# Transformer layer: two gated FFNs around attention and spatial gating mix

A Trainium2 kernel in Tile, and a series of changes to it. Each change is traced through the code, then its result is given.

The kernel keeps the activations `x` transposed in SBUF and multiplies them with weights streamed by the sync queue into `raw` tiles, each split into a high and a low F32R part so that three matmuls give nearly fp32 products. `ffn` runs gate, up and down GEMMs chunk by chunk, and `mix` runs the projections, attention, a spatial gating branch and the output GEMMs. While the main code issues GEMMs, `tick` adds up an estimate of their time and advances side generators such as `mixing` and `rstat`, so the small attention and norm work is interleaved in code order. Evacuations that need a norm factor are deferred until `holder["R"]` exists. Tile derives the waits from the tiles that instructions read and write; dictionary keys such as `S["u"]` only steer where in the code a side step lands.

## The inputs

The reference program's inputs, by name, type and shape:

~~~text
x_prompt: float32 [1, 512, 1024]
x_sample: float32 [8, 4, 1024]
cache_k_win: float32 [1, 8, 128, 2, 64]
cache_v_win: float32 [1, 8, 128, 2, 64]
norm_ffn1: float32 [1, 1024]
ffn1_gate: float32 [1, 1024, 2816]
ffn1_up: float32 [1, 1024, 2816]
ffn1_down: float32 [1, 2816, 1024]
norm_mix: float32 [1, 1024]
w_in: float32 [1, 1024, 1792]
attn_sinks: float32 [1, 8]
gmlp_v_norm: float32 [1, 512]
gmlp_w_s: float32 [1, 8, 128, 128]
gmlp_b_s: float32 [1, 8, 128]
norm_attn_out: float32 [1, 512]
norm_gmlp_out: float32 [1, 512]
w_out: float32 [1, 1024, 1024]
norm_ffn2: float32 [1, 1024]
ffn2_gate: float32 [1, 1024, 2816]
ffn2_up: float32 [1, 1024, 2816]
ffn2_down: float32 [1, 2816, 1024]
norm_final: float32 [1024]
~~~

## The kernel

This version passes the check below. Parts that the changes do not touch are left out, as marked.

~~~python
import numpy as np
import concourse.bass as bass
import concourse.tile as tile
from concourse import mybir
F32 = mybir.dt.float32
F32R = mybir.dt.float32r
AF = mybir.ActivationFunctionType
ALU = mybir.AluOpType
PSUM = bass.MemoryType.PSUM
D = 1024
ND = 8
DFF = 2816
NF = 22
NP = 512
NSMP = 32
NT = NP + NSMP
HT = NT // 2
EPS = 1e-6
CHUNKS = {1: [(0, 4), (4, 6), (10, 6), (16, 6)], 2: [(0, 6), (6, 6), (12, 6), (18, 4)]}
P_MM = 113.4
RAW_BUFS = 4
W_BUFS = 5
class Prog:
    def __init__(self, tc, a):
        self.tc = tc
        self.nc = tc.nc
        self.a = a
        self.side = []
        self.credit = 0.0
        self.n3 = 0
        self.deferred = []
    def tick(self, ns):
        self.credit += ns
        while self.side and self.credit >= self.side[0][1]:
            self.credit = 0.0
            self._advance()
    def _advance(self):
        g = self.side[0][0]
        try:
            self.side[0][1] = next(g)
        except StopIteration:
            self.side.pop(0)
    def drain(self):
        while self.side:
            self._advance()
        self.credit = 0.0
    def add_side(self, gen, first=0.0):
        if not self.side:
            self.credit = 0.0
        self.side.append([gen, first])
    def defer(self, holder, fn):
        self.deferred.append(fn)
        self.flush(holder, 2)
    def flush(self, holder, keep=0):
        while self.deferred and ("R" in holder or len(self.deferred) > keep):
            if "R" not in holder:
                self.drain()
            self.deferred.pop(0)()
    def stream(self, units):
        self.units = units
        self.pieces = []
        for ui, (ap, nk) in enumerate(units):
            for c in range(2):
                self.pieces.append((ui, c, nk))
        self.raw = {}
        self.w = {}
        self.next_load = 0
        self.next_hi = 0
        self.next_lo = 0
        self.late = {}
    def load_one(self, parts=1, between=None):
# ... lines 72 to 78 left out
        t = self.p_raw.tile([128, 1024], F32, tag="raw", name=f"raw{i}")
        w = nk * 128 // parts
        for j in range(parts):
            self.nc.sync.dma_start(out=t[:, j * w:(j + 1) * w], in_=self.units[ui][0][:, c, j * w:(j + 1) * w])
            if between:
                between(j)
        self.raw[i] = t
    def conv_part(self, i, j, parts):
        w = self.pieces[i][2] * 128 // parts
        s = slice(j * w, (j + 1) * w)
        h, l = self.w[i]
        self.nc.scalar.activation(h[:, s], self.raw[i][:, s], AF.Copy)
        self.nc.vector.tensor_tensor(l[:, s], self.raw[i][:, s], h[:, s], op=ALU.subtract)
    def conv_hi(self, parts=1, now=True):
# ... lines 93 to 97 left out
        h = self.p_w.tile([128, 1024], F32R, tag="wh", name=f"wh{i}")
        if not now:
            self.w[i] = [h, self.p_w.tile([128, 1024], F32R, tag="wl", name=f"wl{i}")]
            return
        for j in range(parts):
            self.nc.scalar.activation(h[:, j * w:(j + 1) * w], self.raw[i][:, j * w:(j + 1) * w], AF.Copy)
        self.w[i] = [h, None]
    def conv_lo(self, parts=1):
        i = self.next_lo
# ... lines 107 to 110 left out
        l = self.p_w.tile([128, 1024], F32R, tag="wl", name=f"wl{i}")
# ... lines 112 to 117 left out
    def conv_step(self):
        self.conv_lo()
        self.conv_hi()
    def gemm_T(self, acc, piece, off, rhs_h, rhs_l, order, gs=(0, 1)):
        mm = self.nc.tensor.matmul
        wh, wl = self.w[piece]
        n = len(order)
        for i, k in enumerate(order):
# ... lines 126 to 128 left out
            for g in gs:
                mm(acc[:, g, :HT], wh[:, ws], h[:, g * HT:(g + 1) * HT], start=first, stop=False)
            for g in gs:
                mm(acc[:, g, :HT], wh[:, ws], l[:, g * HT:(g + 1) * HT], start=False, stop=False)
            for g in gs:
                mm(acc[:, g, :HT], wl[:, ws], h[:, g * HT:(g + 1) * HT], start=False, stop=last)
            self.tick(3 * len(gs) * P_MM)
    def acc(self, name, three=False):
        if three:
            self.n3 += 1
            if self.n3 % 3 == 0:
                return self.p_sp.tile([128, 2, 512], F32, tag="sp", name=name)
        return self.p_acc.tile([128, 2, 512], F32, tag="acc", name=name)
    @staticmethod
    def g2(ap):
        return ap.rearrange("p (g n) -> p g n", g=2)
    def rstat(self, ss, n, tag, holder, wait=2700.0):
        nc = self.nc
        pss = self.p_ms.tile([128, 8], F32, tag="tr", name=f"pss_{tag}")
        for s in range(5):
            t0 = min(s * 128, NT - 128)
            nc.tensor.matmul(pss[:, s:s + 1], ss[:, t0:t0 + 128], self.ones[:, 0:1], start=True, stop=True)
        nc.tensor.matmul(pss[0:32, 5:6], ss[:, NP:NT], self.ones[:, 0:1], start=True, stop=True)
        var = self.p_st.tile([128, 6], F32, tag="var", name=f"var_{tag}")
        rs = self.p_st.tile([128, 6], F32, tag="rs", name=f"rs_{tag}")
        nc.vector.memset(var[:, 5:6], 1.0)
        nc.vector.tensor_scalar(var[:, 0:5], pss[:, 0:5], 1.0 / n, EPS, op0=ALU.mult, op1=ALU.add)
        nc.vector.tensor_scalar(var[0:32, 5:6], pss[0:32, 5:6], 1.0 / n, EPS, op0=ALU.mult, op1=ALU.add)
        nc.gpsimd.tensor_tensor(rs, var, self.mhalf, op=ALU.pow)
        dg = self.p_st.tile([128, 5, 128], F32, tag="sq", name=f"dg_{tag}")
        nc.vector.tensor_tensor(dg, self.ident[:, None, :].to_broadcast([128, 5, 128]),
                                rs[:, 0:5][:, :, None].to_broadcast([128, 5, 128]), op=ALU.mult)
        holder["rs"] = rs
        yield wait
        b0 = self.p_ms.tile([128, 512], F32, tag="tr", name=f"rb0_{tag}")
        b1 = self.p_ms.tile([128, 512], F32, tag="po", name=f"rb1_{tag}")
        nc.tensor.matmul(b0, self.ones, dg[:, 0:4, :], start=True, stop=True)
        nc.tensor.matmul(b1[:, 0:128], self.ones, dg[:, 4, :], start=True, stop=True)
        R = self.p_st.tile([128, NT], F32, tag="R", name=f"R_{tag}")
        nc.scalar.copy(R[:, 0:NP], b0)
        nc.vector.tensor_copy(R[:, NP:NT], b1[:, 96:128])
        holder["R"] = R
    def sq_acc(self, x_ap, ss, first, tag, eng=None):
        nc = self.nc
        if first:
            nc.scalar.activation(ss, x_ap, AF.Square)
            return
        n = x_ap.shape[-1]
        sq = self.p_st.tile([128, 5, 128], F32, tag="sq", name=f"sq_{tag}")
        sq = sq.rearrange("p a b -> p (a b)")[:, 0:n]
        nc.scalar.activation(sq, x_ap, AF.Square)
        (eng or nc.vector).tensor_tensor(ss, ss, sq, op=ALU.add)
    def split_gain(self, x_ap, gcol, hi, lo):
        nc = self.nc
        nc.scalar.activation(hi, x_ap, AF.Copy, scale=gcol)
        nc.vector.scalar_tensor_tensor(out=lo, in0=x_ap, scalar=gcol, in1=hi, op0=ALU.mult, op1=ALU.subtract)
    def down(self, tag, ci, f0, nf, pc, H, post, final):
        nc = self.nc
        last = ci == 3
        def add_half(ad, m, gs):
            lo, hi = gs[0] * HT, gs[-1] * HT + HT
            xm = self.x[:, m, lo:hi]
            v = (lambda t: self.g2(t)) if len(gs) == 2 else (lambda t: t)
            src = ad[:, :, :HT] if len(gs) == 2 else ad[:, gs[0], :HT]
            nc.vector.scalar_tensor_tensor(out=v(xm), in0=src, scalar=0.5, in1=v(xm), op0=ALU.mult, op1=ALU.add)
        groups = [(0,), (1,)] if last and final else [(0, 1)]
        for gs in groups:
            for m in range(ND):
                p, off = (pc + m, 0) if nf > 4 else (pc + m // 2, (m % 2) * nf)
                ad = self.acc(f"ad{tag}_{ci}_{m}_{gs[0]}", True)
                self.gemm_T(ad, p, off, lambda k: H[f0 + k][0], lambda k: H[f0 + k][1], range(nf), gs)
                add_half(ad, m, gs)
                if last:
                    if final:
                        final(m, gs[0])
                    else:
                        post(m)
                if nf > 4 or m % 2:
                    self.conv_step()
    def ffn(self, tag, piece0, holder, post, final=None):
        nc = self.nc
        tc = self.tc
        chunks = CHUNKS[1 if tag == "a" else 2]
        with tc.tile_pool(name=f"h_{tag}", bufs=1) as p_h, tc.tile_pool(name=f"f_{tag}", bufs=2) as p_f:
            H = {}
            pc = piece0
            for ci, (f0, nf) in enumerate(chunks):
                for f in range(f0, f0 + nf):
                    ag = self.acc(f"ag{tag}_{f}", True)
                    self.gemm_T(ag, pc, 0, self.rh, self.rl, range(ND))
                    self.conv_step()
                    s = p_f.tile([128, NT], F32, tag="s", name=f"s{tag}_{f}")
                    def ev_gate(ag=ag, s=s):
                        nc.vector.tensor_tensor(self.g2(s), ag[:, :, :HT], self.g2(holder["R"]), op=ALU.mult)
                        nc.scalar.activation(s, s, AF.Silu)
                    self.defer(holder, ev_gate)
                    pc += 1
                    au = self.acc(f"au{tag}_{f}", True)
                    self.gemm_T(au, pc, 0, self.rh, self.rl, range(ND))
                    self.conv_step()
                    pc += 1
                    H[f] = (p_h.tile([128, NT], F32R, tag="hh", bufs=8, name=f"hh{tag}_{f}"),
                            p_h.tile([128, NT], F32R, tag="hl", bufs=8, name=f"hl{tag}_{f}"))
                    hp = p_f.tile([128, NT], F32, tag="hp", name=f"hp{tag}_{f}")
                    def ev_up(au=au, s=s, hp=hp, h=H[f]):
                        nc.vector.tensor_tensor(s, s, holder["R"], op=ALU.mult)
                        nc.vector.tensor_tensor(self.g2(hp), au[:, :, :HT], self.g2(s), op=ALU.mult)
                        nc.scalar.activation(h[0], hp, AF.Copy)
                        nc.vector.tensor_tensor(h[1], hp, h[0], op=ALU.subtract)
                    self.defer(holder, ev_up)
                self.flush(holder)
                self.down(tag, ci, f0, nf, pc, H, post, final)
                pc += ND if nf > 4 else ND // 2
        return pc
    def rh(self, k):
        return self.xh[:, self.xo[k], :]
    def rl(self, k):
        return self.xl[:, self.xo[k], :]
    def post_norm(self, gains, ss, tag, lag=0):
        def hi(m):
            self.nc.scalar.activation(self.rh(m), self.x[:, m, :], AF.Copy, scale=gains[:, m:m + 1])
            self.sq_acc(self.x[:, m, :], ss, m == 0, f"{tag}{m}", self.nc.gpsimd)
        def lo(m):
            self.nc.vector.scalar_tensor_tensor(out=self.rl(m), in0=self.x[:, m, :], scalar=gains[:, m:m + 1],
                                                in1=self.rh(m), op0=ALU.mult, op1=ALU.subtract)
        def f(m):
            hi(m)
            if m >= lag:
                lo(m - lag)
            if m == ND - 1:
                for i in range(ND - lag, ND):
                    lo(i)
        return f
    def mix(self, pc, hold):
# ... lines 263 to 269 left out
        with tc.tile_pool(name="mx", bufs=1) as pm, tc.tile_pool(name="mxr", bufs=2) as pr, scratch:
            pb = scratch.enter_context(tc.tile_pool(name="mxb", bufs=2))
            def big(name):
                return pb.tile([128, 2048], F32, tag="big", name=name)
# ... lines 274 to 277 left out
            qT = pm.tile([128, 4, NT], F32, name="qT")
            yT = qT
            qs = pm.tile([128, 2, 8, 4, 4], F32, name="qs")
            nc.gpsimd.memset(qs, 0.0)
            KH = pm.tile([128, 2, NP], F32R, name="KH")
            KL = pm.tile([128, NP], F32R, name="KL")
            Q = (self.xh, self.xl)
            kT = pm.tile([128, NT], F32, name="kT")
            vt = pm.tile([128, 4, 128], F32, name="vt")
            vs = pm.tile([32, 128], F32, name="vs")
            gv = pm.tile([128, 5, 512], F32, name="gv")
            u = pm.tile([128, 4, NT], F32, name="u")
            ssa = self.p_st.tile([128, NT], F32, tag="ss", bufs=1, name="ssa")
            def t544(name):
                return pr.tile([128, NT], F32, tag="t", bufs=4, name=name)
            S = {}
            def exps(so, mx, sink, nh, w, key):
                st = pr.tile([128, 5, 8], F32, tag="smst", bufs=2, name=f"st{key}")
                nm, es, sm, mm_, rd = (st[:, i, :nh] for i in range(5))
                nc.vector.tensor_tensor(mm_, mx, sink, op=ALU.max)
                nc.vector.tensor_scalar(nm, mm_, -1.0, None, op0=ALU.mult)
                nc.vector.tensor_tensor(es, sink, mm_, op=ALU.subtract)
                nc.scalar.activation(es, es, AF.Exp)
                for h in range(nh):
                    nc.scalar.activation(so[:, h, :w], so[:, h, :w], AF.Exp, bias=nm[:, h:h + 1],
                                         accum_out=sm[:, h:h + 1])
                return st
            def norms(so, st, nh, w):
                es, sm, rd = st[:, 1, :nh], st[:, 2, :nh], st[:, 4, :nh]
                nc.vector.tensor_tensor(sm, sm, es, op=ALU.add)
                nc.vector.reciprocal(rd, sm)
                for h in range(nh):
                    nc.vector.tensor_scalar(so[:, h, :w], so[:, h, :w], rd[:, h:h + 1], None, op0=ALU.mult)
            def scores(n, jp):
# ... lines 312 to 314 left out
                if jp == 0:
                    S[n] = (big(f"so{n}").rearrange("p (h s) -> p h s", h=8),
                            pr.tile([128, 8], F32, tag="mx", name=f"mx{n}"), w)
                so, mx, w = S[n]
                sp = self.p_sp.tile([128, 2, 512], F32, tag="sp", name=f"sp{n}_{jp}")
# ... lines 320 to 332 left out
            def probs(n):
                so, mx, w = S[n]
                S["st", n] = exps(so, mx, sinkb, 8, w, n)
            def pnorm(n):
                so, mx, w = S[n]
                norms(so, S["st", n], 8, w)
            def transp(n, kb, g):
                so, mx, w = S[n]
                tp = self.p_ms.tile([128, 512], F32, tag=("tr", "po")[g], name=f"tp{n}_{kb}_{g}")
                for j in range(4):
                    nc.tensor.transpose(tp[:, j * 128:(j + 1) * 128],
                                        so[:, g * 4 + j, kb * 128:(kb + 1) * 128], self.ident)
                t = t544(f"PT{n}_{kb}_{g}")[:, 0:512]
                nc.scalar.copy(t, tp)
                S["PT", n, kb, g] = t
            def pv(n):
                nkb = S[n][2] // 128
                po = self.p_ms.tile([128, 512], F32, tag="tr", name=f"po{n}")
                for kb in range(nkb):
                    for g in range(2):
                        mm(po[g * 64:(g + 1) * 64, :], vt[:, n - nkb + 1 + kb, g * 64:(g + 1) * 64],
                           S["PT", n, kb, g], start=(kb == 0), stop=(kb == nkb - 1))
                nc.vector.tensor_copy(yT[:, :, n * 128:(n + 1) * 128], po.rearrange("p (j q) -> p j q", j=4))
            def sample_scores1():
                sp = self.p_sp.tile([128, 2, 512], F32, tag="sp", name="sps")
                qsv = qs.rearrange("p g b j t -> p g b (j t)")
                for b in range(8):
                    mm(sp[:, 0, b * 32:(b + 1) * 32], kct[:, b, :], qsv[:, :, b, :], start=True, stop=True)
                sT = t544("sT")[:, 0:256].rearrange("p (g b k) -> p g b k", g=2, b=8)
                nc.scalar.copy(sT, sp[:, 0, 0:256].rearrange("p (b g k) -> p g b k", b=8, g=2))
                S["sT"] = sT.rearrange("p g b k -> p g (b k)")
            def sample_scores2():
                qsv = qs.rearrange("p g b j t -> p g (b j t)")
                sT = S["sT"]
                sr = self.p_sp.tile([128, 2, 512], F32, tag="sp", name="srow")
                for g in range(2):
                    gs = slice(g * 64, g * 64 + 64)
                    nc.tensor.transpose(sr[:, g, 0:128], sT[:, g, :], self.ident)
                    mm(sr[:, g, 128:160], qsv[gs, g, :], kT[gs, NP:NT], start=True, stop=True)
                so = t544("sos")[:, 0:320].rearrange("p (g k) -> p g k", g=2)
                mx = pr.tile([128, 8], F32, tag="mx", name="mxs")
                for g in range(2):
                    nc.vector.tensor_tensor_reduce(so[:, g, :], sr[:, g, 0:160], masks, scale=0.125,
                                                   scalar=-3.0e38, op0=ALU.add, op1=ALU.max,
                                                   accum_out=mx[:, g:g + 1])
                S["s"] = (so, exps(so, mx[:, 0:2], self.cols[:, 40:42], 2, 160, "s"))
            def sample_T():
                so, st = S["s"]
                norms(so, st, 2, 160)
                tp = self.p_ms.tile([128, 512], F32, tag="tr", name="tps")
                for g in range(2):
                    nc.tensor.transpose(tp[:, g * 128:(g + 1) * 128], so[:, g, 0:128], self.ident)
                    nc.tensor.transpose(tp[0:32, 256 + g * 128:256 + (g + 1) * 128], so[:, g, 128:160], self.ident)
                t = t544("PTs")
                nc.vector.tensor_copy(t[:, 0:256], tp[:, 0:256])
                nc.vector.tensor_copy(t[0:32, 256:512], tp[0:32, 256:512])
                S["sPT"] = t
            def sample_pv():
                t = S["sPT"]
                po = self.p_ms.tile([128, 512], F32, tag="po", name="pos")
                for g in range(2):
                    gs = slice(g * 64, g * 64 + 64)
                    mm(po[gs, 0:128], vs[:, gs], t[0:32, 256 + g * 128:384 + g * 128], start=True, stop=False)
                    for b in range(8):
                        mm(po[gs, b * 16:(b + 1) * 16], vc[:, b, gs], t[:, g * 128 + b * 16:g * 128 + (b + 1) * 16],
                           start=False, stop=(b == 7))
                nc.vector.tensor_copy(yT[:, :, NP:NT].rearrange("p j (b t) -> p j b t", b=8),
                                      po[:, 0:128].rearrange("p (b j t) -> p j b t", b=8, j=4))
            def k_out():
                tp = self.p_ms.tile([128, 512], F32, tag="po", name="tpk")
                nc.tensor.transpose(tp[:, 0:128], kT[:, 384:512], self.ident)
                nc.tensor.transpose(tp[0:32, 128:256], kT[:, NP:NT], self.ident)
                ko = t544("ko")[:, 0:256].rearrange("p (g k) -> p g k", g=2)
                nc.vector.tensor_copy(ko[:, 0, :], tp[:, 0:128])
                nc.vector.tensor_copy(ko[0:32, 1, :], tp[0:32, 128:256])
                nc.gpsimd.dma_start(out=a["kwp"], in_=ko[:, 0, :])
                for b in range(8):
                    nc.gpsimd.dma_start(out=a["kws"][b, 124:128, :], in_=ko[b * 4:(b + 1) * 4, 1, :])
            def v_out(part):
                vT = vt_["T"]
                if part == 0:
                    tp = self.p_ms.tile([128, 512], F32, tag="tr", name="tpv")
# ... lines 415 to 418 left out
                tp = self.p_ms.tile([128, 512], F32, tag="po", name="tpvs")
                nc.tensor.transpose(tp[0:32, 0:128], vT[:, NP:NT], self.ident)
                nc.vector.tensor_copy(vs, tp[0:32, 0:128])
                nc.gpsimd.dma_start(out=a["vwp"], in_=vt[:, 3, :])
                for b in range(8):
                    nc.gpsimd.dma_start(out=a["vws"][b, 124:128, :], in_=vs[b * 4:(b + 1) * 4, :])
            def y_split():
                for i in range(4):
                    g, hi, lo = self.cols[:, 32 + i:33 + i], self.xh[:, 8 + i, :], self.xl[:, 8 + i, :]
                    nc.vector.tensor_scalar(hi, yT[:, i, :], g, None, op0=ALU.mult)
                    nc.vector.scalar_tensor_tensor(out=lo, in0=yT[:, i, :], scalar=g, in1=hi, op0=ALU.mult,
                                                   op1=ALU.subtract)
            def gv_act():
                nc.gpsimd.memset(ssv, 1.0)
                for s in range(5):
                    tn = 128 if s < 4 else 32
                    nc.scalar.activation(gv[:tn, s, :], gv[:tn, s, :], AF.Gelu_apprx_tanh)
            def gv_sq():
                for s in range(5):
                    tn = 128 if s < 4 else 32
                    sqv = t544(f"sqv{s}")
                    nc.vector.tensor_tensor_reduce(sqv[:tn, 0:512], gv[:tn, s, :], gv[:tn, s, :], scale=1.0, scalar=0.0,
                                                   op0=ALU.mult, op1=ALU.add, accum_out=ssv[:tn, s:s + 1])
            def gv_norm():
                nc.gpsimd.tensor_scalar(ssv, ssv, 1.0 / 512, EPS, op0=ALU.mult, op1=ALU.add)
                nc.gpsimd.tensor_tensor(rv, ssv, self.mhalf, op=ALU.pow)
                for s in range(5):
                    tn = 128 if s < 4 else 32
                    nc.vector.tensor_scalar(gv[:tn, s, :], gv[:tn, s, :], rv[:tn, s:s + 1], None, op0=ALU.mult)
            def gv_out(wts):
                for s, tn, n in ((3, 128, "gvp"), (4, 32, "gvs")):
                    t = t544(n)[:, 0:512]
                    nc.gpsimd.tensor_tensor(t[:tn, :], gv[:tn, s, :], wts["gvg"][:tn, :], op=ALU.mult)
                    nc.gpsimd.dma_start(out=a[n], in_=t[:tn, :])
            def spatial_weights():
                t = big("sgw")
                w = {"gvg": t[:, 0:512], "wst": t[:, 512:1536].rearrange("p (h t) -> p h t", h=8),
                     "bst": t[:, 1536:2048].rearrange("p (i t) -> p i t", i=4),
                     "wss": rC[0:32, 0:256].rearrange("p (h t) -> p h t", h=8)}
                nc.sync.dma_start(out=w["gvg"], in_=a["gvg"].to_broadcast([128, 512]))
                nc.sync.dma_start(out=w["wst"], in_=a["wst"])
                nc.sync.dma_start(out=w["wss"], in_=a["wss"])
                for e in range(2):
                    nc.sync.dma_start(out=w["bst"][e * 64:(e + 1) * 64],
                                        in_=a["bs"][e:e + 1].to_broadcast([64, 4, 128]))
                for n, q in (("wst", 128), ("wss", 32)):
                    nc.gpsimd.affine_select(out=w[n], in_=w[n], pattern=[[0, 8], [1, q]], base=0,
                                            channel_multiplier=-1, compare_op=ALU.is_ge, fill=0.0)
                return w
            def spatial(w, i):
                mp = self.p_ms.tile([128, 512], F32, tag="tr", name=f"mp{i}")
                msp = self.p_ms.tile([128, 512], F32, tag="po", name=f"msp{i}")
                for c in range(4):
                    for e in range(2):
                        h = 2 * i + e
                        mm(mp[e * 64:(e + 1) * 64, c * 128:(c + 1) * 128], gv[:, c, h * 64:(h + 1) * 64],
                           w["wst"][:, h, :], start=True, stop=True)
                for e in range(2):
                    h = 2 * i + e
                    mm(msp[e * 64:(e + 1) * 64, 0:32], gv[0:32, 4, h * 64:(h + 1) * 64], w["wss"][:, h, :],
                       start=True, stop=True)
                gc = self.cols[:, 42 + i:43 + i]
                mt = kT
                nc.vector.scalar_tensor_tensor(out=mt[:, 0:NP].rearrange("p (c t) -> p c t", c=4),
                                               in0=mp.rearrange("p (c t) -> p c t", c=4), scalar=gc,
                                               in1=w["bst"][:, i:i + 1, :].to_broadcast([128, 4, 128]),
                                               op0=ALU.mult, op1=ALU.add)
                nc.vector.scalar_tensor_tensor(out=mt[:, NP:NT].rearrange("p (b t) -> p b t", b=8),
                                               in0=msp[:, 0:32].rearrange("p (b t) -> p b t", b=8), scalar=gc,
                                               in1=w["bst"][:, i:i + 1, 0:4].to_broadcast([128, 8, 4]),
                                               op0=ALU.mult, op1=ALU.add)
                nc.vector.tensor_tensor(u[:, i, :], u[:, i, :], mt, op=ALU.mult)
            def u_split(i, ssg):
                self.split_gain(u[:, i, :], self.cols[:, 36 + i:37 + i], self.xh[:, 4 + i, :], self.xl[:, 4 + i, :])
                self.sq_acc(u[:, i, :], ssg, i == 0, f"g{i}")
            def u_gelu(j):
                nc.scalar.activation(u[:, j, :], u[:, j, :], AF.Gelu_apprx_tanh)
            def mixing():
                sample_scores1()
                yield 600.0
                v_out(0)
                yield 500.0
                k_out()
                yield 500.0
# ... lines 503 to 520 left out
                for n in range(4):
# ... lines 522 to 533 left out
                    if n < 2:
# ... lines 535 to 539 left out
                        if n == 1:
                            gv_act()
                    else:
                        yield 2000.0
                    pnorm(n + 1)
                    if n == 2:
                        gv_norm()
                        for j in range(4):
                            if ("u", j) in S:
                                u_gelu(j)
                        S["gelu"] = 1
                    yield 1500.0
                spatial(w, 0)
                yield 500.0
                spatial(w, 1)
                yield 500.0
                pv(3)
                y_split()
                S["split"] = 1
                for i in range(4):
                    self.sq_acc(yT[:, i, :], ssa, i == 0, f"a{i}", nc.gpsimd)
                while "u" not in S:
                    yield 300.0
                yield 3000.0
                ssg = rS
                ra = self.rstat(ssa, 512, "a", hold_a)
                next(ra)
                u_split(0, ssg)
                u_split(1, ssg)
                yield 2700.0
                for _ in ra:
                    pass
                yield 1500.0
                for i in (2, 3):
                    spatial(w, i)
                    u_split(i, ssg)
                    yield 1500.0
                S["spatial"] = 1
                yield 2000.0
                gv_out(w)
                yield from self.rstat(ssg, 512, "g", hold_g)
            ssv = pm.tile([128, 6], F32, name="ssv")
            rv = pm.tile([128, 6], F32, name="rv")
            hold_a = {}
            hold_g = {}
            CR, SR = rC, rS
            pend = []
            vt_ = {}
            kq = [("k", 0), ("q", 0), ("q", 1), ("q", 2), ("q", 3), ("v", 0)]
            def ev_z(i, kind, j, ac):
                R = hold["R"]
                if i == 0:
                    nc.vector.tensor_tensor(CR, rC, R, op=ALU.mult)
                    nc.vector.tensor_tensor(SR, rS, R, op=ALU.mult)
                if kind == "v":
                    vT = vt_["T"] = t544("vT")
                    nc.vector.tensor_tensor(g2(vT), ac[:, :, :HT], g2(R), op=ALU.mult)
                    split_z(*pend.pop())
                    return
                rot = t544(f"rot{i}")
                for b in range(4):
                    nc.scalar.copy(g2(rot[b * 32:(b + 1) * 32, :]), ac[(b ^ 1) * 32:(b ^ 1) * 32 + 32, :, :HT])
                if pend:
                    split_z(*pend.pop())
                zc = kT if kind == "k" else t544(f"zc{i}")
                nc.vector.tensor_tensor(g2(zc), ac[:, :, :HT], g2(CR), op=ALU.mult)
                nc.vector.tensor_tensor(rot, rot, SR, op=ALU.mult)
                nc.vector.tensor_tensor(zc, zc, rot, op=ALU.add)
                pend.append((kind, j, zc))
            def split_z(kind, j, dst):
                for g in range(2):
                    own, oth = (slice(0, 64), slice(64, 128)) if g == 0 else (slice(64, 128), slice(0, 64))
                    src = dst[own, 0:NP]
                    if kind == "k":
                        nc.scalar.copy(KH[own, g, :], src)
                        nc.scalar.copy(KH[oth, g, :], src)
                        nc.vector.tensor_tensor(KL[own, :], src, KH[own, g, :], op=ALU.subtract)
                    else:
                        qq = Q[g][:, 8 + j, 0:NP]
                        nc.scalar.copy(qq[own, :], src)
                        nc.vector.tensor_tensor(qq[oth, :], src, qq[own, :], op=ALU.subtract)
                        nc.vector.tensor_copy(qs[own, g, :, j, :],
                                              dst[own, NP:NT].rearrange("p (b t) -> p b t", b=8))
            for i, (kind, j) in enumerate(kq):
                ac = self.acc(f"z{kind}{j}", True)
                self.gemm_T(ac, pc, 0, self.rh, self.rl, range(ND))
                pc += 1
# ... lines 627 to 629 left out
            R = hold["R"]
            rs = hold["rs"]
            def tok_gemm(out, s, p):
                t0, tn = s * 128, (128 if s < 4 else 32)
                for k in range(ND):
                    wh, wl = self.w[p + k // 4]
                    ws = slice((k % 4) * 256, (k % 4) * 256 + 256)
                    oo = out[:tn, 0, 0:256]
                    xh, xl = self.xh[:, k, t0:t0 + tn], self.xl[:, k, t0:t0 + tn]
                    mm(oo, xh, wh[:, ws], start=(k == 0), stop=False)
                    mm(oo, xh, wl[:, ws], start=False, stop=False)
                    mm(oo, xl, wh[:, ws], start=False, stop=(k == ND - 1))
                    self.tick(3 * 107.0)
            self.add_side(mixing(), 4000.0)
            for gh in range(2):
                for s in range(5):
                    ac = self.acc(f"zg{gh}{s}")
                    tok_gemm(ac, s, pc)
                    tn, col = (128, rs[:, s:s + 1]) if s < 4 else (32, rs[0:32, 5:6])
                    nc.scalar.activation(gv[:tn, s, gh * 256:(gh + 1) * 256], ac[:tn, 0, 0:256], AF.Copy, scale=col)
                    if gh == 1 and s == 1:
                        self.conv_step()
                self.conv_step()
                pc += 2
            S["gv"] = 1
            for j in range(4):
                ac = self.acc(f"zu{j}")
# ... lines 657 to 669 left out
            for half in range(2):
                yo = 8 if half == 0 else 4
                for m in range(ND):
                    if half == 1 and m == 0:
# ... lines 674 to 680 left out
                    def ev_a(m=m, ac=ac):
                        xm = self.x[:, m, :]
                        t = t544(f"oa{m}")
                        nc.vector.tensor_tensor(g2(t), ac[:, :, :HT], g2(hold_a["R"]), op=ALU.mult)
                        nc.gpsimd.tensor_tensor(xm, xm, t, op=ALU.add)
                    def ev_g(m=m, ac=ac):
                        xm = self.x[:, m, :]
                        t = t544(f"og{m}")
                        if m == 0:
                            S["ss2"] = self.p_st.tile([128, NT], F32, tag="ss", bufs=1, name="ss2")
                            S["post"] = self.post_norm(self.cols[:, 16:24], S["ss2"], "n3", 1)
                        nc.vector.tensor_tensor(g2(t), ac[:, :, :HT], g2(hold_g["R"]), op=ALU.mult)
                        nc.vector.tensor_tensor(xm, xm, t, op=ALU.add)
                        S["post"](m)
# ... lines 695 to 702 left out
    def run(self):
# ... lines 704 to 706 left out
        P = 128
# ... lines 708 to 721 left out
        with ExitStack() as ctx:
            pool = lambda name, bufs, **k: ctx.enter_context(tc.tile_pool(name=name, bufs=bufs, **k))
# ... lines 724 to 731 left out
            self.x = self.p_c.tile([128, ND, NT], F32, name="x")
            self.xh = self.p_c.tile([128, 12, NT], F32R, name="xh")
            self.xl = self.p_c.tile([128, 12, NT], F32R, name="xl")
            self.xo = list(range(ND))
            self.cols = self.p_c.tile([128, 48], F32, name="cols")
            self.ident = self.p_c.tile([128, 128], F32, name="ident")
# ... lines 738 to 743 left out
            self.ones = self.p_c.tile([128, 128], F32, name="ones")
            nc.vector.memset(self.ones, 1.0)
            self.mhalf = self.p_c.tile([128, 6], F32, name="mhalf")
# ... lines 747 to 749 left out
            def late():
                for n, w in (("rope_c", NT), ("rope_s", NT), ("mask_p", 256), ("mask_s", 160), ("sinks", 8)):
                    t = p_pre.tile([128, w], F32, name=f"pre_{n}")
                    src = a["sinks"].to_broadcast([128, 8]) if n == "sinks" else a[n]
                    nc.sync.dma_start(out=t, in_=src)
                    self.pre.append(t)
                nc.sync.dma_start(out=a["kws"][:, 0:124, :], in_=a["kc"][:, 4:128, :])
                nc.sync.dma_start(out=a["vws"][:, 0:124, :], in_=a["vcr"][:, 4:128, :])
            self.late = {14: late}
            ss = self.p_st.tile([128, NT], F32, tag="ss", bufs=1, name="ss0")
# ... lines 760 to 780 left out
            ss1 = self.p_st.tile([128, NT], F32, tag="ss", bufs=1, name="ss1")
# ... lines 782 to 787 left out
            ss3 = self.p_st.tile([128, NT], F32, tag="ss", bufs=1, name="ss3")
            def fin(m, g):
                self.sq_acc(self.x[:, m, g * HT:(g + 1) * HT], ss3[:, g * HT:(g + 1) * HT], m == 0, f"fin{m}{g}")
                if m == ND - 1:
                    gen = self.final_norm(ss3, g)
                    if g == 0:
                        self.add_side(gen, 1500.0)
                    else:
                        self.drain()
                        for _ in gen:
                            pass
            self.ffn("b", pc, h3, None, fin)
    def final_norm(self, ss, g):
# ... lines 801 to 803 left out
        pss = self.p_ms.tile([128, 512], F32, tag="tr", name=f"pssf{g}")
        for s, o in enumerate(offs):
            nc.tensor.matmul(pss[:, s:s + 1], ss[:, t0 + o:t0 + o + 128], self.ones[:, 0:1], start=True, stop=True)
        var = self.p_st.tile([128, 6], F32, tag="var", name=f"varf{g}")
        rs = self.p_st.tile([128, 6], F32, tag="rs", name=f"rsf{g}")
        nc.vector.tensor_scalar(var[:, 0:3], pss[:, 0:3], 1.0 / D, EPS, op0=ALU.mult, op1=ALU.add)
        nc.gpsimd.tensor_tensor(rs[:, 0:3], var[:, 0:3], self.mhalf[:, 0:3], op=ALU.pow)
        dg = self.p_st.tile([128, 5, 128], F32, tag="sq", name=f"dgf{g}")
# ... lines 812 to 814 left out
        pR = self.p_ms.tile([128, 512], F32, tag="po", name=f"pRf{g}")
# ... lines 816 to 825 left out
def _tables():
    inv = np.float32(10000.0) ** (-np.arange(0, 64, 2, dtype=np.float32) / np.float32(64))
    pos = np.concatenate([np.arange(NP), 2048 + np.tile(np.arange(4), 8)]).astype(np.float32)
    ang = inv[:, None] * pos[None, :]
    c, s = np.cos(ang).astype(np.float32), np.sin(ang).astype(np.float32)
    rope = np.stack([np.tile(c, (4, 1)), np.concatenate([-s, s, -s, s])])
# ... lines 832 to 841 left out
def _arrange(i):
    C = np.ascontiguousarray
# ... lines 844 to 894 left out
_OUTS = {"y": (128, ND, NT), "kwp": (128, 128), "vwp": (128, 128), "kws": (8, 128, 128), "vws": (8, 128, 128),
         "gvp": (128, 512), "gvs": (32, 512)}
def build(arrays):
    import concourse.bacc as bacc
    nc = bacc.Bacc("TRN2", target_bir_lowering=False, num_devices=1)
    a = {}
    for n, v in arrays.items():
        a[n] = nc.dram_tensor(n, v.shape, F32, kind="ExternalInput").ap()
    for n, s in _OUTS.items():
        a[n] = nc.dram_tensor(n, s, F32, kind="ExternalOutput").ap()
    with tile.TileContext(nc) as tc:
        Prog(tc, a).run()
    return nc
# ... lines 908 to 922 left out
~~~

## The check

Each version is built for the chip and then run in the instruction-level simulator with its race detector on. The run must end, and the outputs must be finite and agree with the reference within bounds. A version can fail by a data race (a PSUM bank conflict among them), a semaphore race, a deadlock, NaN or inf, wrong values, a read of memory that it has not written, or a refusal by the build. The simulator fills memory that was never written with NaN and refuses most reads of bytes that still belong to an earlier tile. Tile gives a tile its slot at its first write; tiles of one tag take their slots in the order in which the code first writes them, while other ready work may be reordered; a deadlock over slots is found when the kernel is built.

## Change 1, to the kernel above

~~~diff
--- before.py
+++ after.py
@@ -449,7 +449,7 @@
                 for s, tn, n in ((3, 128, "gvp"), (4, 32, "gvs")):
                     t = t544(n)[:, 0:512]
                     nc.gpsimd.tensor_tensor(t[:tn, :], gv[:tn, s, :], wts["gvg"][:tn, :], op=ALU.mult)
-                    nc.gpsimd.dma_start(out=a[n], in_=t[:tn, :])
+                    nc.sync.dma_start(out=a[n], in_=t[:tn, :])
             def spatial_weights():
                 t = big("sgw")
                 w = {"gvg": t[:, 0:512], "wst": t[:, 512:1536].rearrange("p (h t) -> p h t", h=8),
~~~

The two stores that `gv_out` makes from its scratch tile `t` to `gvp` and `gvs` are now issued from the sync queue instead of the gpsimd queue. Two things are to be checked: whether each store reads `t` only after the gpsimd multiply has written it, and whether the sync queue, which also issues the loads into `raw`, can always proceed past a store that waits.

`nc.gpsimd.tensor_tensor(t[:tn, :], ...)` writes the tile and the next line's `dma_start` reads the same rows, 128 for `gvp` and 32 for `gvs`. The framework derives that read-after-write from the tile, whichever queue issues the store, and the next owner of the slot waits for the store's completion in the same way. Source and destination are both F32, so the store needs neither cast nor accumulate, the DMA features that the Trainium skill's DMA page ties to gpsimd. Each store reads finished data.

By the same page the issuing sequencer does the waiting, so later `raw` loads stand behind a waiting store. The store waits for the multiply, which needs `gv` from `gv_norm`, `wts["gvg"]` and a slot of tag `t`. All of that comes from earlier code: `spatial_weights` issued the `gvg` load before `spatial` used `w`, and any earlier GEMM used pieces whose `load_one` had already run. The loads among these that the multiply depends on are ahead of the store on the sync queue, because the store depends on them in turn, whatever other ready work is reordered. No load behind it feeds the multiply, so the queue always moves on.

Verdict: it passes the check.

Result: the version passed the check.

## Change 2, to the kernel above

This one passes the check and is taken as given; a later change starts from it.

~~~diff
--- before.py
+++ after.py
@@ -142,7 +142,7 @@
     @staticmethod
     def g2(ap):
         return ap.rearrange("p (g n) -> p g n", g=2)
-    def rstat(self, ss, n, tag, holder, wait=2700.0):
+    def rstat(self, ss, n, tag, holder, wait=2700.0, eng=None, mid=None):
         nc = self.nc
         pss = self.p_ms.tile([128, 8], F32, tag="tr", name=f"pss_{tag}")
         for s in range(5):
~~~

## Change 3, on top of change 2

~~~diff
--- before.py
+++ after.py
@@ -155,6 +155,8 @@
         nc.vector.tensor_scalar(var[:, 0:5], pss[:, 0:5], 1.0 / n, EPS, op0=ALU.mult, op1=ALU.add)
         nc.vector.tensor_scalar(var[0:32, 5:6], pss[0:32, 5:6], 1.0 / n, EPS, op0=ALU.mult, op1=ALU.add)
         nc.gpsimd.tensor_tensor(rs, var, self.mhalf, op=ALU.pow)
+        if mid:
+            yield mid
         dg = self.p_st.tile([128, 5, 128], F32, tag="sq", name=f"dg_{tag}")
         nc.vector.tensor_tensor(dg, self.ident[:, None, :].to_broadcast([128, 5, 128]),
                                 rs[:, 0:5][:, :, None].to_broadcast([128, 5, 128]), op=ALU.mult)
@@ -166,7 +168,7 @@
         nc.tensor.matmul(b1[:, 0:128], self.ones, dg[:, 4, :], start=True, stop=True)
         R = self.p_st.tile([128, NT], F32, tag="R", name=f"R_{tag}")
         nc.scalar.copy(R[:, 0:NP], b0)
-        nc.vector.tensor_copy(R[:, NP:NT], b1[:, 96:128])
+        (nc.vector.tensor_copy if eng is None else eng)(R[:, NP:NT], b1[:, 96:128])
         holder["R"] = R
     def sq_acc(self, x_ap, ss, first, tag, eng=None):
         nc = self.nc
@@ -436,8 +438,7 @@
             def gv_sq():
                 for s in range(5):
                     tn = 128 if s < 4 else 32
-                    sqv = t544(f"sqv{s}")
-                    nc.vector.tensor_tensor_reduce(sqv[:tn, 0:512], gv[:tn, s, :], gv[:tn, s, :], scale=1.0, scalar=0.0,
+                    nc.vector.tensor_tensor_reduce(kT[:tn, 0:512], gv[:tn, s, :], gv[:tn, s, :], scale=1.0, scalar=0.0,
                                                    op0=ALU.mult, op1=ALU.add, accum_out=ssv[:tn, s:s + 1])
             def gv_norm():
                 nc.gpsimd.tensor_scalar(ssv, ssv, 1.0 / 512, EPS, op0=ALU.mult, op1=ALU.add)
@@ -449,7 +450,7 @@
                 for s, tn, n in ((3, 128, "gvp"), (4, 32, "gvs")):
                     t = t544(n)[:, 0:512]
                     nc.gpsimd.tensor_tensor(t[:tn, :], gv[:tn, s, :], wts["gvg"][:tn, :], op=ALU.mult)
-                    nc.gpsimd.dma_start(out=a[n], in_=t[:tn, :])
+                    nc.sync.dma_start(out=a[n], in_=t[:tn, :])
             def spatial_weights():
                 t = big("sgw")
                 w = {"gvg": t[:, 0:512], "wst": t[:, 512:1536].rearrange("p (h t) -> p h t", h=8),
@@ -562,10 +563,8 @@
                     yield 300.0
                 yield 3000.0
                 ssg = rS
-                ra = self.rstat(ssa, 512, "a", hold_a)
+                ra = self.rstat(ssa, 512, "a", hold_a, 2700.0, nc.scalar.copy)
                 next(ra)
-                u_split(0, ssg)
-                u_split(1, ssg)
                 yield 2700.0
                 for _ in ra:
                     pass
@@ -575,9 +574,10 @@
                     u_split(i, ssg)
                     yield 1500.0
                 S["spatial"] = 1
-                yield 2000.0
+                yield 3300.0
+                yield from self.rstat(ssg, 512, "g", hold_g, 2700.0, nc.scalar.copy, 3000.0)
+                yield 1000.0
                 gv_out(w)
-                yield from self.rstat(ssg, 512, "g", hold_g)
             ssv = pm.tile([128, 6], F32, name="ssv")
             rv = pm.tile([128, 6], F32, name="rv")
             hold_a = {}
~~~

This gives `rstat` an optional pause and copy engine, makes `kT` the scratch of `gv_sq`, moves `gv_out` last with sync-queue stores, and drops two `u_split` calls. Two things are to be checked: whether every reader of the keys in `kT` precedes `gv_sq` in the code, and whether `ssg` and rows 4 to 7 of `xh` and `xl` are fully written before they are read.

`gv_sq` now writes `kT[:tn, 0:512]`. Columns 0 to 511 of the keys are read by `split_z` for kind `"k"` and, at `kT[:, 384:512]`, by `k_out`. Both come before the `n` loop, in which `gv_act()` prepares the `gv` that `gv_sq` squares. `sample_scores2` reads `kT[gs, NP:NT]`, columns 512 to 543, which the scratch leaves alone. The printed key readers are safe.

`ssg = rS`, and `SR` is the same tile, so it holds the rope sines times `R`. `sq_acc` overwrites its target only when `first` is true, which for `ssg` was `i == 0` in `u_split(0, ssg)`. The only calls left are those of `for i in (2, 3):`, and both add. `ssg` therefore keeps the old sines and lacks the squares of `u` rows 0 and 1, and `rstat` builds `hold_g["R"]` from it.

`u_split` was also what put `u` into rows `4 + i`. Rows 6 and 7 are written; rows 4 and 5 of `xh` and `xl` still hold the gain-scaled input that `tok_gemm` read. They are finite, so the second half (`yo` = 4) adds wrong finite values to `x`.

Verdict: it gives wrong values.

Result: the version gave wrong values.

~~~text
output 0 (1, 512, 1024): relative error 6.721e-01 (under 2e-2 is asked for); farthest at (0, 310, 926): 31.810989379882812 for -36.81687927246094
output 1 (8, 4, 1024): relative error 6.589e-01 (under 2e-2 is asked for); farthest at (2, 1, 957): -8.754648208618164 for 47.6923713684082
output 2 (1, 1, 128, 2, 64): relative error 5.311e-06 (under 2e-2 is asked for); farthest at (0, 0, 118, 1, 1): -1.7949113845825195 for -1.7946712970733643
output 3 (1, 1, 128, 2, 64): relative error 9.811e-07 (under 2e-2 is asked for); farthest at (0, 0, 112, 0, 61): 6.269180774688721 for 6.269193172454834
output 4 (1, 8, 128, 2, 64): relative error 1.091e-05 (under 2e-2 is asked for); farthest at (0, 0, 125, 0, 1): 2.2571654319763184 for 2.2580199241638184
[cut]
~~~

## Change 4, to the kernel above

~~~diff
--- before.py
+++ after.py
@@ -465,32 +465,33 @@
                     nc.gpsimd.affine_select(out=w[n], in_=w[n], pattern=[[0, 8], [1, q]], base=0,
                                             channel_multiplier=-1, compare_op=ALU.is_ge, fill=0.0)
                 return w
-            def spatial(w, i):
-                mp = self.p_ms.tile([128, 512], F32, tag="tr", name=f"mp{i}")
-                msp = self.p_ms.tile([128, 512], F32, tag="po", name=f"msp{i}")
-                for c in range(4):
+            def spatial(w, ssg):
+                for i in range(4):
+                    mp = self.p_ms.tile([128, 512], F32, tag="tr", name=f"mp{i}")
+                    msp = self.p_ms.tile([128, 512], F32, tag="po", name=f"msp{i}")
+                    for c in range(4):
+                        for e in range(2):
+                            h = 2 * i + e
+                            mm(mp[e * 64:(e + 1) * 64, c * 128:(c + 1) * 128], gv[:, c, h * 64:(h + 1) * 64],
+                               w["wst"][:, h, :], start=True, stop=True)
                     for e in range(2):
                         h = 2 * i + e
-                        mm(mp[e * 64:(e + 1) * 64, c * 128:(c + 1) * 128], gv[:, c, h * 64:(h + 1) * 64],
-                           w["wst"][:, h, :], start=True, stop=True)
-                for e in range(2):
-                    h = 2 * i + e
-                    mm(msp[e * 64:(e + 1) * 64, 0:32], gv[0:32, 4, h * 64:(h + 1) * 64], w["wss"][:, h, :],
-                       start=True, stop=True)
-                gc = self.cols[:, 42 + i:43 + i]
-                mt = kT
-                nc.vector.scalar_tensor_tensor(out=mt[:, 0:NP].rearrange("p (c t) -> p c t", c=4),
-                                               in0=mp.rearrange("p (c t) -> p c t", c=4), scalar=gc,
-                                               in1=w["bst"][:, i:i + 1, :].to_broadcast([128, 4, 128]),
-                                               op0=ALU.mult, op1=ALU.add)
-                nc.vector.scalar_tensor_tensor(out=mt[:, NP:NT].rearrange("p (b t) -> p b t", b=8),
-                                               in0=msp[:, 0:32].rearrange("p (b t) -> p b t", b=8), scalar=gc,
-                                               in1=w["bst"][:, i:i + 1, 0:4].to_broadcast([128, 8, 4]),
-                                               op0=ALU.mult, op1=ALU.add)
-                nc.vector.tensor_tensor(u[:, i, :], u[:, i, :], mt, op=ALU.mult)
-            def u_split(i, ssg):
-                self.split_gain(u[:, i, :], self.cols[:, 36 + i:37 + i], self.xh[:, 4 + i, :], self.xl[:, 4 + i, :])
-                self.sq_acc(u[:, i, :], ssg, i == 0, f"g{i}")
+                        mm(msp[e * 64:(e + 1) * 64, 0:32], gv[0:32, 4, h * 64:(h + 1) * 64], w["wss"][:, h, :],
+                           start=True, stop=True)
+                    gc = self.cols[:, 42 + i:43 + i]
+                    mt = t544(f"mt{i}")
+                    nc.vector.scalar_tensor_tensor(out=mt[:, 0:NP].rearrange("p (c t) -> p c t", c=4),
+                                                   in0=mp.rearrange("p (c t) -> p c t", c=4), scalar=gc,
+                                                   in1=w["bst"][:, i:i + 1, :].to_broadcast([128, 4, 128]),
+                                                   op0=ALU.mult, op1=ALU.add)
+                    nc.vector.scalar_tensor_tensor(out=mt[:, NP:NT].rearrange("p (b t) -> p b t", b=8),
+                                                   in0=msp[:, 0:32].rearrange("p (b t) -> p b t", b=8), scalar=gc,
+                                                   in1=w["bst"][:, i:i + 1, 0:4].to_broadcast([128, 8, 4]),
+                                                   op0=ALU.mult, op1=ALU.add)
+                    nc.vector.tensor_tensor(u[:, i, :], u[:, i, :], mt, op=ALU.mult)
+                    self.split_gain(u[:, i, :], self.cols[:, 36 + i:37 + i], self.xh[:, 4 + i, :], self.xl[:, 4 + i, :])
+                    self.sq_acc(u[:, i, :], ssg, i == 0, f"g{i}")
+                    yield 1000.0
             def u_gelu(j):
                 nc.scalar.activation(u[:, j, :], u[:, j, :], AF.Gelu_apprx_tanh)
             def mixing():
@@ -549,33 +550,29 @@
                                 u_gelu(j)
                         S["gelu"] = 1
                     yield 1500.0
-                spatial(w, 0)
-                yield 500.0
-                spatial(w, 1)
+                ssg = rS
+                sp = spatial(w, ssg)
+                next(sp)
                 yield 500.0
                 pv(3)
                 y_split()
                 S["split"] = 1
                 for i in range(4):
                     self.sq_acc(yT[:, i, :], ssa, i == 0, f"a{i}", nc.gpsimd)
+                yield 1500.0
+                next(sp)
                 while "u" not in S:
                     yield 300.0
                 yield 3000.0
-                ssg = rS
                 ra = self.rstat(ssa, 512, "a", hold_a)
                 next(ra)
-                u_split(0, ssg)
-                u_split(1, ssg)
                 yield 2700.0
                 for _ in ra:
                     pass
                 yield 1500.0
-                for i in (2, 3):
-                    spatial(w, i)
-                    u_split(i, ssg)
-                    yield 1500.0
+                yield from sp
                 S["spatial"] = 1
-                yield 2000.0
+                yield 3000.0
                 gv_out(w)
                 yield from self.rstat(ssg, 512, "g", hold_g)
             ssv = pm.tile([128, 6], F32, name="ssv")
~~~

`spatial` becomes a generator that absorbs `u_split`, takes `mt` from `t544` instead of `kT`, and runs its first two steps before the wait for `"u"`. Two things are to be checked: whether `mt0` can get a slot of tag `t` while the `PT3` tiles await `pv(3)`, and whether rows 4 and 5 of `xh` and `xl` have had their last GEMM read when `split_gain` overwrites them.

Tag `t` has `bufs=4`. `big` gives each of 8 heads 256 columns, two key blocks, so `pv(3)` reads four tiles `S["PT", 3, kb, g]`. Between the first `next(sp)` and `pv(3)` stands only a `yield`, so all four are written before `mt0` and read after it. `mt0` is a fifth tile and must wait for `pv(3)`.

`pv(3)` writes `po3`, tag `tr`, which follows `mp0` in that tag. The Trainium skill's PSUM page gives eight 2 KiB banks. `acc` with `three` rotates over three two-bank tiles, two left unread by `flush(holder, 2)` while the third fills; one bank remains for `tr` and one for `po`. So `po3` waits for `mp0`, whose reader is the `scalar_tensor_tensor` that writes `mt0`. The circle closes: `mt0` needs a `PT3` slot, `PT3` needs `po3`, `po3` needs `mp0` released, `mp0` needs `mt0`.

Rows 4 and 5 are now overwritten ahead of `while "u" not in S`, so that wait no longer protects them. The slot circle is met first, when the kernel is built.

Verdict: it deadlocks.

Result: the version deadlocked.

~~~text
DeadlockException: Deadlock detected!
Tile mt0_5560 (needed by I-5561, InstTensorScalarPtr from kernel.py::483) is waiting for a slot of tag 't' of pool 'mxr' (bufs=4); all of that tag's slots are held by PT3_0_0_5492, PT3_0_1_5505, PT3_1_0_5518, PT3_1_1_5531.
Tile po3_5573 (needed by I-5574, InstMatmult from kernel.py::353) is waiting for a slot of tag 'tr' of pool 'ms' (bufs=1); all of that tag's slots are held by mp0_5548.
Tile raw93_5658 (needed by I-5659, InstDMACopy from kernel.py::82) is waiting for a slot of tag 'raw' of pool 'raw' (bufs=4); all of that tag's slots are held by raw89_5306, raw90_5312, raw91_5433, raw92_5537.
If the tiles on a line above must be live at the same time, raise bufs= for their tag or give some of them another tag.
  line 908, in kernel: nc = build(arrays)
  line 902, in build: with tile.TileContext(nc) as tc:
~~~
